# Post-norm residual update, output store and score masking reworked to shorten dependent chains

A Trainium2 kernel in raw Bass, reviewed for correctness before it was run.

## The reference

~~~python
import jax, jax.numpy as jnp
from jax import lax
import numpy as np
D_MODEL = 1024
BATCH = 1
SEQ = 256
DEPTH = 2
CHUNK = 64
Q_BLOCK = 128
RMS_EPS = 1e-6
ROPE_THETA = 10000.0
NEG_INF = -1e30
A_HEADS = 16
A_KV_HEADS = 2
A_GROUP = A_HEADS // A_KV_HEADS
A_HEAD_DIM = 64
A_WINDOW = 128
A_WIN_CHUNKS = A_WINDOW // CHUNK
B_HEADS = 8
B_Q_LORA = 384
B_KV_LORA = 256
B_NOPE = 64
B_ROPE = 32
B_V = 64
B_QK = B_NOPE + B_ROPE
D_FF = 4 * D_MODEL
IN_SPLITS = (A_HEADS * A_HEAD_DIM, A_KV_HEADS * A_HEAD_DIM, A_KV_HEADS * A_HEAD_DIM,
             B_Q_LORA, B_KV_LORA + B_ROPE, D_MODEL, D_MODEL)
IN_COLS = sum(IN_SPLITS)
IN_OFFSETS = tuple(int(v) for v in np.cumsum(IN_SPLITS)[:-1])
kernel_name = "hybrid_swa_sink_mla_gated_encoder"
def rms_norm(x, g):
    xf = x.astype(jnp.float32)
    y = xf * lax.rsqrt(jnp.mean(xf * xf, axis=-1, keepdims=True) + RMS_EPS)
    return (y * g.astype(jnp.float32)).astype(x.dtype)
def rope_angles(positions, dim):
    inv_freq = ROPE_THETA ** (-jnp.arange(0, dim, 2, dtype=jnp.float32) / dim)
    ang = positions.astype(jnp.float32)[..., None] * inv_freq
    return jnp.cos(ang), jnp.sin(ang)
def apply_rope(x, cos, sin):
    c = cos[:, :, None, :]
    s = sin[:, :, None, :]
    xf = x.astype(jnp.float32)
    x1, x2 = jnp.split(xf, 2, axis=-1)
    return jnp.concatenate([x1 * c - x2 * s, x2 * c + x1 * s], axis=-1).astype(x.dtype)
def swa_sink_attention(q, k, v, sinks):
    B, S = q.shape[:2]
    n_chunks = S // CHUNK
    qc = q.reshape(B, n_chunks, CHUNK, A_KV_HEADS, A_GROUP, A_HEAD_DIM)
    def band(t):
        tc = t.reshape(B, n_chunks, CHUNK, A_KV_HEADS, A_HEAD_DIM)
        tp = jnp.pad(tc, ((0, 0), (A_WIN_CHUNKS - 1, 0), (0, 0), (0, 0), (0, 0)))
        return jnp.concatenate([tp[:, j:j + n_chunks] for j in range(A_WIN_CHUNKS)], axis=2)
    kb = band(k)
    vb = band(v)
    key_chunk = (jnp.arange(n_chunks)[:, None] - (A_WIN_CHUNKS - 1)
                 + jnp.repeat(jnp.arange(A_WIN_CHUNKS), CHUNK)[None, :])
    valid = key_chunk >= 0
    scale = A_HEAD_DIM ** -0.5
    s = jnp.einsum('bcqkgd,bcskd->bckgqs', qc, kb).astype(jnp.float32) * scale
    s = jnp.where(valid[None, :, None, None, None, :], s, NEG_INF)
    sink = sinks.astype(jnp.float32).reshape(A_KV_HEADS, A_GROUP)[None, None, :, :, None, None]
    logits = jnp.concatenate([s, jnp.broadcast_to(sink, s.shape[:-1] + (1,))], axis=-1)
    p = jax.nn.softmax(logits, axis=-1)[..., :-1].astype(v.dtype)
    o = jnp.einsum('bckgqs,bcskd->bcqkgd', p, vb)
    return o.reshape(B, S, A_HEADS * A_HEAD_DIM)
def mla_attention(q, k, v):
    B, S = q.shape[:2]
    n_blocks = S // Q_BLOCK
    qb = q.reshape(B, n_blocks, Q_BLOCK, B_HEADS, B_QK).transpose(1, 0, 2, 3, 4)
    key_chunk = jnp.arange(S) // CHUNK
    scale = B_QK ** -0.5
    def block(args):
        qi, i = args
        s = jnp.einsum('bqhd,bkhd->bhqk', qi, k).astype(jnp.float32) * scale
        q_chunk = (i * Q_BLOCK + jnp.arange(Q_BLOCK)) // CHUNK
        mask = key_chunk[None, :] <= q_chunk[:, None]
        s = jnp.where(mask[None, None], s, NEG_INF)
        p = jax.nn.softmax(s, axis=-1).astype(v.dtype)
        return jnp.einsum('bhqk,bkhd->bqhd', p, v)
    o = lax.map(block, (qb, jnp.arange(n_blocks)))
    return o.transpose(1, 0, 2, 3, 4).reshape(B, S, B_HEADS * B_V)
def hybrid_layer(x, cos_a, sin_a, cos_b, sin_b, g_mix_pre, g_mix_post, g_mlp_pre, g_mlp_post,
                 w_in, b_gate, sinks, q_norm, kv_norm, w_uq, w_ukv, w_oa, w_ob, w_out,
                 w_mlp_in, w_mlp_out):
    B, S = x.shape[:2]
    u = rms_norm(x, g_mix_pre)
    proj = u @ w_in
    qa, ka, va, cq, ckv, ga, gb = jnp.split(proj, IN_OFFSETS, axis=-1)
    qa = apply_rope(qa.reshape(B, S, A_HEADS, A_HEAD_DIM), cos_a, sin_a)
    ka = apply_rope(ka.reshape(B, S, A_KV_HEADS, A_HEAD_DIM), cos_a, sin_a)
    va = va.reshape(B, S, A_KV_HEADS, A_HEAD_DIM)
    y_a = swa_sink_attention(qa, ka, va, sinks)
    cq = rms_norm(cq, q_norm)
    qb = (cq @ w_uq).reshape(B, S, B_HEADS, B_QK)
    q_nope, q_pe = jnp.split(qb, [B_NOPE], axis=-1)
    qb = jnp.concatenate([q_nope, apply_rope(q_pe, cos_b, sin_b)], axis=-1)
    c_kv, k_pe = jnp.split(ckv, [B_KV_LORA], axis=-1)
    c_kv = rms_norm(c_kv, kv_norm)
    kv = (c_kv @ w_ukv).reshape(B, S, B_HEADS, B_NOPE + B_V)
    k_nope, vb = jnp.split(kv, [B_NOPE], axis=-1)
    k_pe = apply_rope(k_pe[:, :, None, :], cos_b, sin_b)
    kb = jnp.concatenate([k_nope, jnp.broadcast_to(k_pe, (B, S, B_HEADS, B_ROPE))], axis=-1)
    y_b = mla_attention(qb, kb, vb)
    gate_a = jax.nn.sigmoid(ga + b_gate[0])
    gate_b = jax.nn.sigmoid(gb + b_gate[1])
    mixed = gate_a * (y_a @ w_oa) + gate_b * (y_b @ w_ob)
    x = x + rms_norm(mixed @ w_out, g_mix_post)
    h = rms_norm(x, g_mlp_pre)
    h = jnp.square(jax.nn.relu(h @ w_mlp_in)) @ w_mlp_out
    return x + rms_norm(h, g_mlp_post)
def setup_inputs(seed: int = 0) -> dict:
    key = jax.random.key(seed)
    ks = jax.random.split(key, 24)
    def w(k, shape, fan_in):
        return jax.random.normal(k, shape, jnp.float32) * fan_in ** -0.5
    def gain(k, n):
        return 1.0 + 0.05 * jax.random.normal(k, (DEPTH, n), jnp.float32)
    x = jax.random.normal(ks[0], (BATCH, SEQ, D_MODEL), jnp.float32)
    positions = jnp.broadcast_to(jnp.arange(SEQ, dtype=jnp.int32)[None, :], (BATCH, SEQ))
    return {
        "x": x,
        "positions": positions,
        "g_mix_pre": gain(ks[1], D_MODEL),
        "g_mix_post": gain(ks[2], D_MODEL),
        "g_mlp_pre": gain(ks[3], D_MODEL),
        "g_mlp_post": gain(ks[4], D_MODEL),
        "w_in": w(ks[5], (DEPTH, D_MODEL, IN_COLS), D_MODEL),
        "b_gate": 0.1 * jax.random.normal(ks[6], (DEPTH, 2, D_MODEL), jnp.float32),
        "sinks": 0.5 * jax.random.normal(ks[7], (DEPTH, A_HEADS), jnp.float32),
        "q_norm": gain(ks[8], B_Q_LORA),
        "kv_norm": gain(ks[9], B_KV_LORA),
        "w_uq": w(ks[10], (DEPTH, B_Q_LORA, B_HEADS * B_QK), B_Q_LORA),
        "w_ukv": w(ks[11], (DEPTH, B_KV_LORA, B_HEADS * (B_NOPE + B_V)), B_KV_LORA),
        "w_oa": w(ks[12], (DEPTH, A_HEADS * A_HEAD_DIM, D_MODEL), A_HEADS * A_HEAD_DIM),
        "w_ob": w(ks[13], (DEPTH, B_HEADS * B_V, D_MODEL), B_HEADS * B_V),
        "w_out": w(ks[14], (DEPTH, D_MODEL, D_MODEL), D_MODEL),
        "w_mlp_in": w(ks[15], (DEPTH, D_MODEL, D_FF), D_MODEL),
        "w_mlp_out": w(ks[16], (DEPTH, D_FF, D_MODEL), D_FF),
    }
def reference(x, positions, g_mix_pre, g_mix_post, g_mlp_pre, g_mlp_post, w_in, b_gate, sinks,
              q_norm, kv_norm, w_uq, w_ukv, w_oa, w_ob, w_out, w_mlp_in, w_mlp_out):
    cos_a, sin_a = rope_angles(positions, A_HEAD_DIM)
    cos_b, sin_b = rope_angles(positions, B_ROPE)
    for l in range(DEPTH):
        x = hybrid_layer(x, cos_a, sin_a, cos_b, sin_b,
                         g_mix_pre[l], g_mix_post[l], g_mlp_pre[l], g_mlp_post[l],
                         w_in[l], b_gate[l], sinks[l], q_norm[l], kv_norm[l],
                         w_uq[l], w_ukv[l], w_oa[l], w_ob[l], w_out[l],
                         w_mlp_in[l], w_mlp_out[l])
    return x
_drawn_inputs = setup_inputs
def setup_inputs(seed=0):
    import zlib
    import numpy as np
    out = dict(_drawn_inputs(seed))
    spreads = {}
    factors = {'sinks': 8.0}
    for name, (base, spread) in spreads.items():
        noise = np.random.default_rng([zlib.crc32(name.encode()), seed]).standard_normal(out[name].shape)
        drawn = base * np.exp(spread * noise) if base else spread * noise
        out[name] = __import__('jax').numpy.asarray(drawn.astype(out[name].dtype))
    for name, factor in factors.items():
        out[name] = (out[name] * factor).astype(out[name].dtype)
    return out
~~~

## The kernel before

This version passed the check below.

Parts that the change does not touch are left out, as marked.

~~~python
from contextlib import ExitStack
import concourse.bass as bass
import numpy as np
from concourse import mybir
F32 = mybir.dt.float32
F32R = mybir.dt.float32r
I32 = mybir.dt.int32
BF16 = mybir.dt.bfloat16
ALU = mybir.AluOpType
ACT = mybir.ActivationFunctionType
AX = mybir.AxisListType.X
P = 128
D = 1024
SEQ = 256
DEPTH = 2
CHUNK = 64
TT = SEQ // P
KD = D // P
EPS = 1e-6
THETA = 10000.0
NEG = -1e30
AH, AKV, AD = 16, 2, 64
AG = AH // AKV
BH, BQL, BKL, BN, BR, BV = 8, 384, 256, 64, 32, 64
BQK = BN + BR
DFF = 4 * D
COL = 512
KQ, KV = BQL // P, BKL // P
C_Q, C_KV, C_CQ = 0, AH * AD, AH * AD + 2 * AKV * AD
C_CKV = C_CQ + BQL
C_GATE = C_CKV + BKL + BR
SCALE_A = AD ** -0.5
SCALE_B = BQK ** -0.5
NGAIN = KD + KD + KQ + KV
G_PRE, G_MLP, G_QN, G_KVN = 0, KD, 2 * KD, 2 * KD + KQ
GAINS = ((G_PRE, KD), (G_MLP, KD), (G_QN, KQ), (G_KVN, KV))
LOADS = (
# ... lines 38 to 41 left out
NL = len(LOADS)
NP = 2 * NL
RAW = 4
RING = 4
MJ = DFF // COL
L_MLP = 32
L_LOOP = L_MLP + 6
LOOP_J = MJ - 3
# ... lines 50 to 54 left out
QUANTA = ([("A", 0, g, h, 4) for g in range(AKV) for h in (0, 4)]
          + [("A", 1, g, h, 2) for g in range(AKV) for h in (0, 2, 4, 6)]
          + [("B", 0, 0, h, 4) for h in (0, 4)] + [("B", 1, 0, h, 2) for h in (0, 2, 4, 6)])
NQ = len(QUANTA)
NSTEP = NQ + 2
P_STEP = 28
YLAST = [1, 3, 7, 11, 13, 17]
NY = len(YLAST)
EXTRA = {1: [("qA", 1, 0)], 2: [("qA", 1, 1)],
# ... lines 64 to 77 left out
FILLS = fill_order()
NF = len(FILLS)
FILL = {name: i for i, name in enumerate(FILLS)}
HI_KINDS = ("x", "cq", "ckv", "y", "mix", "xm", "h")
HI_FILL = {name: i for i, name in enumerate(f for f in FILLS if f[0] in HI_KINDS)}
NHI = len(HI_FILL)
assert NF % 2 == 0
PROJ = {n: i for i, n in enumerate(("kv", "q0", "q1", "uq0", "uq1", "ukv0", "ukv1"))}
POOL_ROPED = {n: i for i, n in enumerate(("kA", "kpe", "q", "qB"))}
GATED = {n: i for i, n in enumerate(("g0", "g1", "g2", "g3", "oa0", "ob0", "oa1", "ob1"))}
SUMS = {n: i for i, n in enumerate((s, t) for s in ("x", "cq", "ckv", "mixpost", "xm", "mlppost") for t in range(TT))}
NSUM = len(SUMS)
SUM_PARTS = [(n, h) for n in SUMS for h in range(2 if n[0] in ("mixpost", "mlppost") else 1)]
NPART = len(SUM_PARTS)
WIDTH = {"x": D, "cq": BQL, "ckv": BKL, "mixpost": D, "xm": D, "mlppost": D}
class Pos:
    def __init__(self, l, j=None):
        self.l, self.j = l, j
    def count(self, per_layer, n, per_j=0):
        value = self.l * per_layer + n
        return value if self.j is None else value + self.j * per_j
class Steps:
    def __init__(self, eng, sem, per_layer=0, per_j=0):
        self.eng, self.sem, self.per_layer, self.per_j, self.n, self.pos = eng, sem, per_layer, per_j, 0, None
    def link(self, instruction):
        instruction.then_inc(self.sem, 1)
        self.n += 1
        self.eng.wait_ge(self.sem, self.n if self.pos is None else self.pos.count(self.per_layer, self.n, self.per_j))
def build(nc, x_d, pos_d, g_mix_pre, g_mix_post, g_mlp_pre, g_mlp_post, w_in, b_gate, sinks_d, q_norm,
          kv_norm, w_uq, w_ukv, w_oa, w_ob, w_out, w_mlp_in, w_mlp_out, out_d):
    ctx = ExitStack()
    with ctx:
        def sb(name, shape, dt=F32):
            return ctx.enter_context(nc.sbuf_tensor(name, shape, dt))
        def sem(name):
            return ctx.enter_context(nc.semaphore(name))
# ... lines 114 to 164 left out
        acc = [ctx.enter_context(nc.psum_tensor(f"acc{i}", [P, COL], F32)) for i in range(4)]
        sc = [ctx.enter_context(nc.psum_tensor(f"sc{i}", [P, COL], F32)) for i in range(2)]
        tp = [ctx.enter_context(nc.psum_tensor(f"tp{i}", [P, COL], F32)) for i in range(2)]
# ... lines 168 to 199 left out
        gains_turned = sem("gains_turned")
        gains_now = sem("gains_now")
        sinks_loaded = sem("sinks_loaded")
        bias_loaded = sem("bias_loaded")
        post_loaded = sem("post_loaded")
        pos_loaded = sem("pos_loaded")
        ident_ready = sem("ident_ready")
        consts_ready = sem("consts_ready")
        tables_ready = sem("tables_ready")
        freq_ready = sem("freq_ready")
        angles = sem("angles")
        sines = sem("sines")
        vec_step = sem("vec_step")
        pool_step = sem("pool_step")
        act_step = sem("act_step")
        stored = [sem(f"stored{t}") for t in range(TT)]
        def raw_view(p):
            n, N = p // 2, LOADS[p // 2][2]
            k0, k1 = piece_rows(p)
            return raw[:, n % RAW, k0 * N:k1 * N]
        def split_view(buf, p):
            k0, k1 = piece_rows(p)
            return buf[:, p % RING, 0:(k1 - k0) * LOADS[p // 2][2]]
        def stationary(name):
            kind = name[0]
            if kind in ("x", "xm"):
                _, t, h = name
                return s1_hi, s1_lo, 4 * h, 4, t
            if kind == "cq":
                return s2_hi, s2_lo, 0, KQ, name[1]
            if kind == "y":
# ... lines 231 to 268 left out
        def _(sp):
            sp.dma_start(pos_i[:, :], pos_d[0].rearrange("(t p) -> p t", p=P),
                         allow_slow_non_contiguous=True).then_inc(pos_loaded, 16)
            sp.dma_start(x[:, 0, :], x_d[0, 0:P, :]).then_inc(x_loaded[0], 16)
            for src, (c, n) in zip((g_mix_pre, g_mlp_pre, q_norm, kv_norm), GAINS):
                sp.dma_start(gain_rows[DEPTH * c:DEPTH * (c + n), :],
                             src.rearrange("l (k p) -> (l k) p", p=P)).then_inc(gains_loaded, 16)
            def raw_free(pos, n):
                sp.wait_ge(lo_ready, pos.count(NP, 2 * n + 2, 8))
            def load(pos, n, src, wait=True):
                _, nk, N = LOADS[n]
                if wait:
                    raw_free(pos, n)
                sp.dma_start(raw[:, n % RAW, 0:nk * N].rearrange("p (k n) -> p k n", k=nk),
                             src.rearrange("(k p) n -> p k n", p=P)).then_inc(raw_full[n % RAW], 16)
            with sp.Fori(0, DEPTH) as l:
                pos = Pos(l)
                w = w_in[l]
                n = 0
                for c0, N in ((C_CQ, BQL), (C_CKV, BKL + BR), (C_KV, 2 * AKV * AD), (0, COL), (COL, COL)):
                    for h in range(2):
                        if n == 6:
                            raw_free(pos, n)
                            sp.dma_start(sink_in[:, :], sinks_d[l].partition_broadcast(P)).then_inc(sinks_loaded, 16)
                        load(pos, n, w[h * COL:(h + 1) * COL, c0:c0 + N], wait=n != 6)
                        n += 1
# ... lines 295 to 302 left out
                for c in range(4):
                    if c == 3:
                        for i, src in enumerate((g_mix_post, g_mlp_post)):
                            sp.dma_start(post_g[:, i, :], src[l].partition_broadcast(P)).then_inc(post_loaded, 16)
                    for h in range(2):
                        load(pos, n, w[h * COL:(h + 1) * COL, C_GATE + c * COL:C_GATE + (c + 1) * COL])
# ... lines 309 to 318 left out
                    for c in range(2):
                        load(pos, n + c, w_mlp_out[l][bass.ts(j, COL), c * COL:(c + 1) * COL])
                mlp_in(pos, n, 0)
                mlp_in(pos, n + 2, 1)
                mlp_out(pos, n + 4, 0)
                with sp.Fori(0, LOOP_J) as j:
                    here = Pos(l, j)
                    mlp_in(here, L_LOOP, j + 2)
                    mlp_out(here, L_LOOP + 2, j + 1)
                n = L_LOOP + 4 * LOOP_J
                mlp_in(pos, n, MJ - 1)
                mlp_out(pos, n + 2, MJ - 2)
                mlp_out(pos, n + 4, MJ - 1)
                assert n + 6 == NL
            for t in range(TT):
                sp.wait_ge(x_ready[t], 2 + 4 * DEPTH)
                sp.dma_start(out_d[0, t * P:(t + 1) * P, :], x[:, t, :]).then_inc(stored[t], 16)
            for t in range(TT):
                sp.wait_ge(stored[t], 16)
        @block.gpsimd
        def _(pool):
            g = nc.gpsimd
            steps = Steps(pool, pool_step)
            inv = np.float32(THETA) ** (-np.arange(0, AD, 2, dtype=np.float32) / np.float32(AD))
            for i in range(AD // 2):
                ins = g.memset(freq[:, i:i + 1], float(inv[i]))
            ins.then_inc(freq_ready, 1)
            pool.wait_ge(freq_ready, 1)
            steps.link(g.memset(ident[:, :], 0.0))
            g.affine_select(out=ident[:, :], in_=ident[:, :], compare_op=ALU.not_equal, fill=1.0,
                            base=0, pattern=[[-1, P]], channel_multiplier=1).then_inc(ident_ready, 1)
            pool.wait_ge(ident_ready, 1)
            for i, value in enumerate([EPS, -0.5, D ** -0.5]):
                ins = g.memset(norm_k[:, i], value)
            steps.link(ins)
            sel, mk = chunk_of[:, :].bitcast(F32), mask[:, :, :].bitcast(F32)
            steps.link(g.memset(sel, 0.0))
            steps.link(g.memset(mk, 0.0))
            for half in range(2):
                r = 2 * 32 * half
                steps.link(g.memset(sel[r:r + 1, 0:CHUNK], 1.0))
                steps.link(g.memset(sel[r + 32:r + 33, CHUNK:P], 1.0))
                steps.link(g.memset(mk[r:r + 1, 0, CHUNK:P], NEG))
                steps.link(g.memset(mk[r:r + 1, 1:3, P + CHUNK:2 * P], NEG))
                g.memset(mk[r + 32:r + 33, 1, CHUNK:P], NEG).then_inc(consts_ready, 1)
                pool.wait_ge(consts_ready, half + 1)
            pool.wait_ge(sines, 2)
            steps.link(g.tensor_tensor(cost[:, :, :], turns[:, :, :], turns[:, :, :], ALU.mult))
            steps.link(g.tensor_scalar(cost[:, :, :], cost[:, :, :], -2.0, 1.0, ALU.mult, ALU.add))
            g.tensor_scalar(sint[:, :, 0, :], sint[:, :, 1, :], -1.0, None, ALU.mult).then_inc(tables_ready, 1)
            pool.wait_ge(tables_ready, 1)
            def to_rstd(pos, name):
                c = SUMS[name]
                v = var[:, c:c + 1]
                pool.wait_ge(sums_ready, pos.count(NPART, SUM_PARTS.index((name, 0)) + 1))
                steps.link(g.tensor_tensor(v, sums[:, 0, c:c + 1], norm_k[:, 0], ALU.add))
                if (name, 1) in SUM_PARTS:
                    pool.wait_ge(sums_ready, pos.count(NPART, SUM_PARTS.index((name, 1)) + 1))
                    steps.link(g.tensor_tensor(v, v, sums[:, 1, c:c + 1], ALU.add))
                if name[0] == "mlppost":
                    t = name[1]
                    steps.link(g.tensor_tensor(v, v, norm_k[:, 1], ALU.pow))
                    g.tensor_tensor(rstd[:, c:c + 1], v, rstd2[:, t:t + 1], ALU.mult).then_inc(rstd_ready, 1)
                else:
                    g.tensor_tensor(rstd[:, c:c + 1], v, norm_k[:, 1], ALU.pow).then_inc(rstd_ready, 1)
            def pool_rope(q, heads, half, t, stride, copies=None):
                return rope(g, steps, gate_a[:, 1, 0:COL], q, heads, half, t, stride, copies)
            def square(pos, j):
                for t in range(TT):
                    pool.wait_ge(relu_done, pos.count(TT * MJ, TT * j + t + 1, TT))
                    if j > 1:
                        pool.wait_ge(h_split, pos.count(TT * (MJ - 1), TT * (j - 2) + t + 1, TT))
                    g.tensor_tensor(tok[:, t, 0:COL], k_b[:, t, 0:COL], k_b[:, t, 0:COL], ALU.mult).then_inc(h_ready, 1)
            origin = steps.n
            with pool.Fori(0, DEPTH) as l:
                pos = Pos(l)
                steps.per_layer = 35
                steps.pos, first = pos, steps.n
                for t in range(TT):
                    to_rstd(pos, ("x", t))
                for t in range(TT):
                    to_rstd(pos, ("cq", t))
                for t in range(TT):
                    to_rstd(pos, ("ckv", t))
                for t in range(TT):
                    pool.wait_ge(proj_out, pos.count(14, 2 * PROJ["kv"] + t + 1))
                    pool_rope(kv_a[:, t, 0:AKV * AD].rearrange("p (h c d) -> p h c d", h=AKV, c=2), AKV, AD // 2, t, 1)\
                        .then_inc(pool_roped, 1)
                    pool.wait_ge(pool_roped, pos.count(8, t + 1))
                for t in range(TT):
                    pool.wait_ge(latent_out, pos.count(2 * TT, TT + t + 1))
                    kp = latent[:, t, BQL + BKL:BQL + BKL + BR]
# ... lines 411 to 433 left out
                c = SUMS[("xm", 0)]
                pool.wait_ge(rstd_ready, pos.count(NSUM, c + 2))
                steps.link(g.tensor_tensor(rstd2[:, :], rstd[:, c:c + TT], rstd[:, c:c + TT], ALU.mult))
                g.tensor_tensor(rstd2_mean[:, :], rstd2[:, :], norm_k[:, 2].to_broadcast([P, TT]), ALU.mult)\
                    .then_inc(rstd2_ready, 1)
                square(pos, 0)
                square(pos, 1)
# ... lines 441 to 447 left out
        def _(act):
# ... lines 449 to 457 left out
            def hi(pos, upto):
                while state[0] <= upto:
                    p = state[0]
                    n = p // 2
                    if p % 2 == 0:
                        act.wait_ge(raw_full[n % RAW], pos.count(16 * NL // RAW, 16 * (n // RAW + 1), 16))
                    act.wait_ge(piece_used, pos.count(NP, p + 1, 8))
                    s.copy(split_view(w_hi, p), raw_view(p)).then_inc(hi_ready, 1)
                    state[0] += 1
            def turned_hi(pos, name, per_j=0):
# ... lines 468 to 481 left out
                if col is None:
                    s.activation(dst, src, ACT.Copy, scale=0.5 if kind == "mix" else 1.0).then_inc(tp_hi, 1)
                    return
                for k in range(nk):
                    ins = s.activation(dst[:, k, :], src[:, k, :], ACT.Copy, scale=gain[:, col + k:col + k + 1])
                ins.then_inc(tp_hi, 1)
            def sum_squares(name, part, src):
                c = SUMS[name]
                scale = rstd2_mean[:, name[1]:name[1] + 1] if name[0] == "mlppost" else WIDTH[name[0]] ** -0.5
                return s.activation(squares[:, name[1], part * COL:part * COL + src.free_size()], src, ACT.Square,
                                    scale=scale, accum_out=sums[:, part, c:c + 1])
            def sum_x(pos, name, at):
                act.wait_ge(x_loaded[name[1]], 16)
                act.wait_ge(x_ready[name[1]], pos.count(4, at))
                sum_squares(name, 0, x[:, name[1], :]).then_inc(sums_ready, 1)
            def rs(name):
                c = SUMS[name]
                return rstd[:, c:c + 1]
            def wait_rstd(pos, name):
                act.wait_ge(rstd_ready, pos.count(NSUM, SUMS[name] + 1))
            def used(pos, p, per_j=8):
                act.wait_ge(piece_used, pos.count(NP, RING + p + 1, per_j))
            def post_sums(pos, name, p, between=None):
                t = name[1]
                for c in range(2):
                    if t == 0:
                        act.wait_ge(tile0_done, pos.count(4, (0 if name[0] == "mixpost" else 2) + c + 1))
                    else:
                        used(pos, p - 2 + 2 * c)
                    sum_squares(name, c, acc[2 * c + t][:, :]).then_inc(sums_ready, 1)
                    if c == 0 and between is not None:
                        hi(pos, between)
            def relu(pos, j, p, banks):
                used(pos, p)
                for t in range(TT):
                    if j > 0:
                        act.wait_ge(h_ready, pos.count(TT * MJ, TT * (j - 1) + t + 1, TT))
                    s.activation(k_b[:, t, 0:COL], banks[t][:, :], ACT.Relu).then_inc(relu_done, 1)
            def h_hi_of(pos, j, k0, p):
                if p is not None:
                    used(pos, p)
                for b in range(2):
                    act.wait_ge(h_ready, pos.count(TT * MJ, TT * j + b + 1, TT))
                    s.copy(s2_hi[:, k0 + 2 * b:k0 + 2 * b + 2, :], bank_of_h(tok, b)).then_inc(h_hi, 1)
            def exps(pos, i):
                kind, t, g, h, n = QUANTA[i]
# ... lines 528 to 538 left out
            with act.Fori(0, DEPTH) as l:
# ... lines 540 to 560 left out
                for t in range(TT):
                    if t == 0:
                        s.activation(v_tail[:, :], acc[0][CHUNK:P, AKV * AD:2 * AKV * AD], ACT.Copy,
                                     scale=rstd[CHUNK:P, SUMS[("x", 0)]:SUMS[("x", 0)] + 1])
                    s.activation(kv_a[:, t, :], acc[t][:, 0:2 * AKV * AD], ACT.Copy, scale=rs(("x", t))).then_inc(proj_out, 1)
                turned_hi(pos, ("cq", 0))
                turned_hi(pos, ("cq", 1))
                for c, p in ((0, 15), (1, 19)):
                    hi(pos, p + 3)
                    used(pos, p)
                    for t in range(TT):
                        s.activation(q_of_group(t, c), acc[2 * (1 - c) + t][:, :].rearrange("p (h d) -> p h d", h=AG), ACT.Copy,
                                     scale=rs(("x", t))).then_inc(proj_out, 1)
                    if c == 0:
                        turned_hi(pos, ("ckv",))
                for t in range(TT):
                    wait_rstd(pos, ("ckv", t))
                for c, p in ((0, 21), (1, 23)):
                    hi(pos, p + 3)
                    used(pos, p)
                    for t in range(TT):
                        s.activation(gate_b[:, t, c * BQL:(c + 1) * BQL], acc[2 * (1 - c) + t][:, 0:BQL], ACT.Copy,
                                     scale=rs(("cq", t))).then_inc(proj_out, 1)
                for c, p in ((0, 25), (1, 27)):
                    hi(pos, p + 3)
                    used(pos, p)
                    for t in range(TT):
# ... lines 588 to 590 left out
                        s.activation(kd, src[:, :, 0:BN], ACT.Copy, scale=rs(("ckv", t)))
                        s.activation(vd, src[:, :, BN:BN + BV], ACT.Copy, scale=rs(("ckv", t))).then_inc(proj_out, 1)
                for i in range(NSTEP):
                    for name in EXTRA.get(i - 1, []):
# ... lines 595 to 655 left out
                hi(pos, NP - 1)
                act.wait_ge(rstd2_ready, pos.count(1, 1))
                post_sums(pos, ("mlppost", 0), NP - 1)
                post_sums(pos, ("mlppost", 1), NP - 1)
        @block.vector
        def _(dve):
# ... lines 662 to 692 left out
            def lo(pos, upto):
                while state[0] <= upto:
                    p = state[0]
                    dve.wait_ge(hi_ready, pos.count(NP, p + 1, 8))
                    v.tensor_tensor(split_view(w_lo, p), raw_view(p), split_view(w_hi, p).bitcast(F32), ALU.subtract)\
                        .then_inc(lo_ready, 1)
                    state[0] += 1
            def turned_lo(pos, name):
# ... lines 701 to 720 left out
                elif col is None:
                    v.tensor_tensor(dst, src, hiv, ALU.subtract).then_inc(tp_done, 1)
                else:
                    for k in range(nk):
# ... lines 725 to 727 left out
                    ins.then_inc(tp_done, 1)
            def h_lo_of(pos, j, k0):
                for b in range(2):
                    dve.wait_ge(h_hi, pos.count(TT * (MJ - 1), TT * (j - 1) + b + 1, TT))
# ... lines 732 to 758 left out
            def turned(pos, name):
                turned_lo(pos, name) if name[0] in HI_KINDS else turned_copy(pos, name)
            def used(pos, p):
                dve.wait_ge(piece_used, pos.count(NP, RING + p + 1))
            def rs(name):
                c = SUMS[name]
                return rstd[:, c:c + 1]
            def wait_rstd(pos, name):
                dve.wait_ge(rstd_ready, pos.count(NSUM, SUMS[name] + 1))
            def row_maxima(pos, i):
                kind, t, g, h, n = QUANTA[i]
                n, w, skip = quantum_shape(i)
                c = q_col(i)
                dve.wait_ge(scores_ready, pos.count(NQ, i + 1))
                steps.link(v.tensor_reduce(row_max[:, c:c + n],
                                           sc[i % 2][:, :].rearrange("p (h k) -> p h k", h=n)[:, :, skip:w], AX, ALU.max))
# ... lines 775 to 778 left out
                else:
                    v.tensor_scalar(neg_m[:, c:c + n], row_max[:, c:c + n], -SCALE_B, None, ALU.mult).then_inc(neg_max, 1)
                if i in YLAST[:4]:
                    yi = YLAST.index(i)
# ... lines 783 to 786 left out
            def normalise(pos, yi):
# ... lines 788 to 799 left out
                v.tensor_tensor(dst.rearrange("p (h d) -> p h d", h=8),
                                acc[2 + yi % 2][:, :].rearrange("p (h d) -> p h d", h=8),
                                denom[:, c].unsqueeze(2).to_broadcast([P, 8, 64]), ALU.mult).then_inc(y_out, 1)
            def gate_logits(pos, c):
                used(pos, P_STEP + 4 * c + 3)
                if c == 0:
                    dve.wait_ge(pool_roped, pos.count(8, 8))
                    dve.wait_ge(bias_loaded, pos.count(16, 16))
                gt = gate_a if c < 2 else gate_b
                for t in range(TT):
                    v.scalar_tensor_tensor(out=gt[:, t, (c % 2) * COL:(c % 2 + 1) * COL], in0=acc[t][:, :],
                                           scalar=rs(("x", t)), in1=bias_g[:, c * COL:(c + 1) * COL],
                                           op0=ALU.mult, op1=ALU.add).then_inc(gated_out, 1)
            def gated(pos, p, gt, c, banks):
                used(pos, p)
                for t in range(TT):
                    view = gt[:, t, c * COL:(c + 1) * COL]
                    v.scalar_tensor_tensor(out=view, in0=view, scalar=1.0, in1=banks[t][:, :], op0=ALU.add,
                                           op1=ALU.mult).then_inc(gated_out, 1)
            def update_x(pos, name, which):
                t = name[1]
                wait_rstd(pos, name)
                for c in range(2):
                    cols = slice(c * COL, (c + 1) * COL)
                    steps.link(v.scalar_tensor_tensor(out=probs[:, c, :], in0=acc[2 * c + t][:, :], scalar=rs(name),
                                                      in1=post_g[:, which, cols], op0=ALU.mult, op1=ALU.mult))
                    v.tensor_tensor(x[:, t, cols], x[:, t, cols], probs[:, c, :], ALU.add).then_inc(x_ready[t], 1)
                dve.wait_ge(x_ready[t], pos.count(4, 4 + 2 * which))
            state = [0]
            with dve.Fori(0, DEPTH) as l:
                pos = Pos(l)
                state[0] = 0
                steps.pos, first = pos, steps.n
                steps.per_layer = 40
                dve.wait_ge(gains_now, pos.count(1, 1))
                lo(pos, 1)
                turned(pos, ("x", 0, 0))
                turned(pos, ("x", 0, 1))
                lo(pos, 3)
                turned(pos, ("x", 1, 0))
                turned(pos, ("x", 1, 1))
                for n0, (c0, N, pair, p) in enumerate(((0, BQL, 0, 3), (BQL, BKL + BR, 1, 7))):
                    lo(pos, p + 3)
                    if n0 == 0:
                        for t in range(TT):
                            wait_rstd(pos, ("x", t))
                    used(pos, p)
                    for t in range(TT):
                        v.tensor_scalar(latent[:, t, c0:c0 + N], acc[2 * pair + t][:, 0:N], rs(("x", t)), None,
                                        ALU.mult).then_inc(latent_out, 1)
                lo(pos, 14)
                turned(pos, ("cq", 0))
# ... lines 852 to 881 left out
                dve.wait_ge(tanh_done, pos.count(4 * TT, 4 * TT))
                gated(pos, p - 1, gate_a, 0, acc[0:2])
                normalise(pos, 5)
                lo(pos, p + 4)
                turned(pos, ("y", 5))
                lo(pos, 53 + 1)
                gated(pos, 51, gate_b, 0, acc[0:2])
                lo(pos, 55 + 1)
                turned(pos, ("mix", 0, 0))
                turned(pos, ("mix", 0, 1))
                gated(pos, 53, gate_a, 1, sc)
                gated(pos, 55, gate_b, 1, acc[2:4])
                lo(pos, 57 + 3)
                turned(pos, ("mix", 1, 0))
                turned(pos, ("mix", 1, 1))
                lo(pos, 63)
                dve.wait_ge(post_loaded, pos.count(32, 32))
                update_x(pos, ("mixpost", 0), 0)
                lo(pos, 65)
                turned(pos, ("xm", 0, 0))
                turned(pos, ("xm", 0, 1))
                update_x(pos, ("mixpost", 1), 0)
                lo(pos, 67)
                turned(pos, ("xm", 1, 0))
                turned(pos, ("xm", 1, 1))
                dve.wait_ge(tp_done, pos.count(NF, 2 + FILL[("xm", 1, 1)] + 1))
                v.tensor_copy(gain[:, :], gain_all[:, l + 1, :]).then_inc(gains_now, 1)
                lo(pos, 72)
                for t in range(TT):
                    turned(pos, ("h", t))
                lo(pos, 79)
                base = 2 * L_LOOP
                with dve.Fori(0, LOOP_J) as j:
                    here = Pos(l, j)
                    lo(here, base + 4)
                    h_lo_of(here, 1, 0)
                    lo(here, base + 11)
                base += 8 * LOOP_J
                state[0] = base + 4
                lo(pos, base + 4)
                h_lo_of(pos, MJ - 2, 0)
                lo(pos, base + 8)
                h_lo_of(pos, MJ - 1, 4)
                lo(pos, NP - 1)
                update_x(pos, ("mlppost", 0), 1)
                update_x(pos, ("mlppost", 1), 1)
                assert steps.n - first == steps.per_layer, steps.n - first
        @block.tensor
        def _(pe):
            mm = nc.tensor.matmul
            pe.sem_inc(piece_used, RING)
            pe.wait_ge(ident_ready, 1)
            pe.wait_ge(gains_loaded, 16 * len(GAINS))
            n = DEPTH * NGAIN
            nc.tensor.transpose(sc[0][:, 0:n], gain_rows[:, :], ident[0:n, 0:n]).then_inc(gains_turned, 1)
            def turn(pos, name, blocks, per_j=0):
                b = bank(name)
                pe.wait_ge(tp_done, pos.count(NF, FILL[name] + 1, 2))
                for i, src in reversed(list(enumerate(blocks))):
                    rows = src.free_size()
                    ins = nc.tensor.transpose(b[0:rows, i * P:(i + 1) * P], src, ident[:, :])
                ins.then_inc(tp_full, 1)
            def turned(pos, name, per_j=0):
                pe.wait_ge(tp_done, pos.count(NF, 2 + FILL[name] + 1, 2))
            def product(pos, p, k0, stat, banks, start=False, stop=False, tiles=(0, 1), release=True, mark=None):
                a, b = piece_rows(p)
                N = LOADS[p // 2][2]
                h, low = stat
                pe.wait_ge(lo_ready, pos.count(NP, 2 * RAW + p + 1, 8))
                wh = split_view(w_hi, p).rearrange("p (k n) -> p k n", k=b - a)
                wl = split_view(w_lo, p).rearrange("p (k n) -> p k n", k=b - a)
# ... lines 953 to 965 left out
            def turn_x(pos, kind, t):
                pe.wait_ge(x_loaded[t], 16)
                for h in range(2):
                    pe.wait_ge(x_ready[t], pos.count(4, (2 if kind == "xm" else 0) + h + 1))
                    turn(pos, (kind, t, h), [x[:, t, (4 * h + k) * P:(4 * h + k + 1) * P] for k in range(4)])
            def first_product(pos, p0, kind):
                N = LOADS[p0 // 2][2]
                def part(t, xs, ws, pieces, first=False, last=False, release=False):
                    for i in pieces:
                        w = split_view(ws, p0 + i).rearrange("p (k n) -> p k n", k=2)
                        if ws is w_lo:
                            pe.wait_ge(lo_ready, pos.count(NP, 2 * RAW + p0 + i + 1))
                        elif xs is s1_hi:
                            if i % 2 == 0:
                                pe.wait_ge(tp_hi, pos.count(NHI, HI_FILL[(kind, t, i // 2)] + 1))
                            pe.wait_ge(hi_ready, pos.count(NP, p0 + i + 1))
                        for k in range(2):
                            ins = mm(acc[t][:, 0:N], xs[:, 2 * i + k, t * P:(t + 1) * P], w[:, k, :],
# ... lines 984 to 991 left out
                turn_x(pos, kind, 1)
                part(0, s1_hi, w_lo, range(2, 4), last=True)
                part(1, s1_hi, w_hi, range(4), first=True)
                part(1, s1_hi, w_lo, range(4))
                turned(pos, (kind, 1, 1))
                part(1, s1_lo, w_hi, range(4), last=True, release=True)
            def turn_h0(pos):
                for t in range(TT):
                    pe.wait_ge(h_ready, pos.count(TT * MJ, t + 1))
                    turn(pos, ("h", t), [tok[:, t, k * P:(k + 1) * P] for k in range(4)])
            def scores(pos, i):
                kind, t, g, h, n = QUANTA[i]
                n, w, skip = quantum_shape(i)
                if i >= 2:
                    pe.wait_ge(probs_ready, pos.count(NQ, i - 1))
                r0, r1 = (64 * g, 64 * g + 64) if kind == "A" else (0, P)
                which = 0 if t == 0 else (1 if kind == "A" else 2)
                b = sc[i % 2]
                view = b[:, :].rearrange("p (h k) -> p h k", h=n)[:, :, skip:w]
                mk = mask[r0:r1, which, skip:w].unsqueeze(1).to_broadcast([r1 - r0, n, w - skip])
                mm(view, chunk_of[r0:r1, :], mk, start=True, stop=False)
                for a in range(n):
                    if kind == "A":
                        q = qT_a[r0:r1, h + a, t * P:(t + 1) * P]
                        k = kT_a[r0:r1, skip:w]
                    else:
                        q = qT_b[:, h + a, t * P:(t + 1) * P]
                        k = kT_b[:, h + a, 0:w]
                    ins = mm(b[:, a * w + skip:(a + 1) * w], q, k, start=False, stop=(a == n - 1))
                ins.then_inc(scores_ready, 1)
            def turn_probs(pos, i):
                n, w, skip = quantum_shape(i)
                pe.wait_ge(probs_ready, pos.count(NQ, i + 1))
                blocks = []
                for b in range(w // P):
                    for a in range(n):
                        blocks.append(probs[:, i % 2, a * w + b * P + (skip if b == 0 else 0):a * w + (b + 1) * P])
                turn(pos, ("P", i), blocks)
            def values(pos, i):
                kind, t, g, h, n = QUANTA[i]
                n, w, skip = quantum_shape(i)
                yi = first_of_y(i)
                turned(pos, ("P", i))
                if i == 0 or i - 1 in YLAST:
                    if yi >= 2:
                        pe.wait_ge(y_out, pos.count(NY, yi - 1))
                y = acc[2 + yi % 2]
                for a in range(n):
                    for b in range(w // P):
# ... lines 1041 to 1068 left out
            with pe.Fori(0, DEPTH) as l:
# ... lines 1070 to 1142 left out
                turned(pos, ("mix", 1, 1))
                def finish(pos, p, k0, stat):
                    for t in range(TT):
                        for i in range(4):
# ... lines 1147 to 1149 left out
                def mlp_in(pos, p, between=None):
                    for i in range(4):
                        if i == 2 and between is not None:
                            between()
                        pe.wait_ge(lo_ready, pos.count(NP, 2 * RAW + p + i + 1, 8))
                        wh, wl = (split_view(w, p + i).rearrange("p (k n) -> p k n", k=2) for w in (w_hi, w_lo))
                        for f in range(4):
# ... lines 1157 to 1163 left out
                def h_is_split(pos, j):
                    pe.wait_ge(h_split, pos.count(TT * (MJ - 1), TT * j, TT))
                def mlp_out(pos, p, start=False):
                    for i in range(4):
                        product(pos, p + i, 0, s2, pair[i // 2], start and i % 2 == 0)
# ... lines 1169 to 1186 left out
_INS = ["x", "positions", "g_mix_pre", "g_mix_post", "g_mlp_pre", "g_mlp_post", "w_in", "b_gate", "sinks",
        "q_norm", "kv_norm", "w_uq", "w_ukv", "w_oa", "w_ob", "w_out", "w_mlp_in", "w_mlp_out"]
def kernel(**inputs):
# ... lines 1190 to 1193 left out
    for name in _INS:
        a = np.ascontiguousarray(inputs[name])
        arrays["in_" + name] = a
        args.append(nc.dram_tensor("in_" + name, a.shape, mybir.dt.from_np(a.dtype), kind="ExternalInput").ap())
    out = nc.dram_tensor("out_x", (1, SEQ, D), F32, kind="ExternalOutput").ap()
# ... lines 1199 to 1202 left out
~~~

## The change

The change shortens the chain that ends each residual update. VectorE multiplies the PSUM result by the post-norm gain as soon as the matmuls finish, while ScalarE is still summing squares. Only one fused multiply-add into `x` then remains after `rstd` arrives, and the `rstd2` factor moves from GpSimd into the early product. The final store goes out in column halves, and the attention mask becomes a smaller matmul issued after the head scores, covering only the half-blocks that can be masked.

~~~diff
--- before.py
+++ after.py
@@ -211,9 +211,9 @@
         sines = sem("sines")
         vec_step = sem("vec_step")
         pool_step = sem("pool_step")
         act_step = sem("act_step")
-        stored = [sem(f"stored{t}") for t in range(TT)]
+        stored = [sem(f"stored{i}") for i in range(2 * TT)]
         def raw_view(p):
             n, N = p // 2, LOADS[p // 2][2]
             k0, k1 = piece_rows(p)
             return raw[:, n % RAW, k0 * N:k1 * N]
@@ -330,12 +330,14 @@
                 mlp_out(pos, n + 2, MJ - 2)
                 mlp_out(pos, n + 4, MJ - 1)
                 assert n + 6 == NL
             for t in range(TT):
-                sp.wait_ge(x_ready[t], 2 + 4 * DEPTH)
-                sp.dma_start(out_d[0, t * P:(t + 1) * P, :], x[:, t, :]).then_inc(stored[t], 16)
-            for t in range(TT):
-                sp.wait_ge(stored[t], 16)
+                for c in range(2):
+                    sp.wait_ge(x_ready[t], 4 * DEPTH + c + 1)
+                    cols = slice(c * COL, (c + 1) * COL)
+                    sp.dma_start(out_d[0, t * P:(t + 1) * P, cols], x[:, t, cols]).then_inc(stored[2 * t + c], 16)
+            for done in stored:
+                sp.wait_ge(done, 16)
         @block.gpsimd
         def _(pool):
             g = nc.gpsimd
             steps = Steps(pool, pool_step)
@@ -374,14 +376,9 @@
                 steps.link(g.tensor_tensor(v, sums[:, 0, c:c + 1], norm_k[:, 0], ALU.add))
                 if (name, 1) in SUM_PARTS:
                     pool.wait_ge(sums_ready, pos.count(NPART, SUM_PARTS.index((name, 1)) + 1))
                     steps.link(g.tensor_tensor(v, v, sums[:, 1, c:c + 1], ALU.add))
-                if name[0] == "mlppost":
-                    t = name[1]
-                    steps.link(g.tensor_tensor(v, v, norm_k[:, 1], ALU.pow))
-                    g.tensor_tensor(rstd[:, c:c + 1], v, rstd2[:, t:t + 1], ALU.mult).then_inc(rstd_ready, 1)
-                else:
-                    g.tensor_tensor(rstd[:, c:c + 1], v, norm_k[:, 1], ALU.pow).then_inc(rstd_ready, 1)
+                g.tensor_tensor(rstd[:, c:c + 1], v, norm_k[:, 1], ALU.pow).then_inc(rstd_ready, 1)
             def pool_rope(q, heads, half, t, stride, copies=None):
                 return rope(g, steps, gate_a[:, 1, 0:COL], q, heads, half, t, stride, copies)
             def square(pos, j):
                 for t in range(TT):
@@ -391,9 +388,9 @@
                     g.tensor_tensor(tok[:, t, 0:COL], k_b[:, t, 0:COL], k_b[:, t, 0:COL], ALU.mult).then_inc(h_ready, 1)
             origin = steps.n
             with pool.Fori(0, DEPTH) as l:
                 pos = Pos(l)
-                steps.per_layer = 35
+                steps.per_layer = 33
                 steps.pos, first = pos, steps.n
                 for t in range(TT):
                     to_rstd(pos, ("x", t))
                 for t in range(TT):
@@ -815,23 +812,34 @@
                 for t in range(TT):
                     view = gt[:, t, c * COL:(c + 1) * COL]
                     v.scalar_tensor_tensor(out=view, in0=view, scalar=1.0, in1=banks[t][:, :], op0=ALU.add,
                                            op1=ALU.mult).then_inc(gated_out, 1)
-            def update_x(pos, name, which):
+            def update_x(pos, name, which, p):
                 t = name[1]
+                for c in range(2):
+                    if t == 0:
+                        dve.wait_ge(tile0_done, pos.count(4, 2 * which + c + 1))
+                    else:
+                        used(pos, p - 2 + 2 * c)
+                    src, dst, gain_row = acc[2 * c + t][:, :], probs[:, c, :], post_g[:, which, c * COL:(c + 1) * COL]
+                    if name[0] == "mlppost":
+                        ins = v.scalar_tensor_tensor(out=dst, in0=src, scalar=rstd2[:, t:t + 1], in1=gain_row,
+                                                     op0=ALU.mult, op1=ALU.mult)
+                    else:
+                        ins = v.tensor_tensor(dst, src, gain_row, ALU.mult)
+                steps.link(ins)
                 wait_rstd(pos, name)
                 for c in range(2):
                     cols = slice(c * COL, (c + 1) * COL)
-                    steps.link(v.scalar_tensor_tensor(out=probs[:, c, :], in0=acc[2 * c + t][:, :], scalar=rs(name),
-                                                      in1=post_g[:, which, cols], op0=ALU.mult, op1=ALU.mult))
-                    v.tensor_tensor(x[:, t, cols], x[:, t, cols], probs[:, c, :], ALU.add).then_inc(x_ready[t], 1)
+                    v.scalar_tensor_tensor(out=x[:, t, cols], in0=probs[:, c, :], scalar=rs(name), in1=x[:, t, cols],
+                                           op0=ALU.mult, op1=ALU.add).then_inc(x_ready[t], 1)
                 dve.wait_ge(x_ready[t], pos.count(4, 4 + 2 * which))
             state = [0]
             with dve.Fori(0, DEPTH) as l:
                 pos = Pos(l)
                 state[0] = 0
                 steps.pos, first = pos, steps.n
-                steps.per_layer = 40
+                steps.per_layer = 36
                 dve.wait_ge(gains_now, pos.count(1, 1))
                 lo(pos, 1)
                 turned(pos, ("x", 0, 0))
                 turned(pos, ("x", 0, 1))
@@ -895,13 +903,13 @@
                 turned(pos, ("mix", 1, 0))
                 turned(pos, ("mix", 1, 1))
                 lo(pos, 63)
                 dve.wait_ge(post_loaded, pos.count(32, 32))
-                update_x(pos, ("mixpost", 0), 0)
+                update_x(pos, ("mixpost", 0), 0, 63)
                 lo(pos, 65)
                 turned(pos, ("xm", 0, 0))
                 turned(pos, ("xm", 0, 1))
-                update_x(pos, ("mixpost", 1), 0)
+                update_x(pos, ("mixpost", 1), 0, 63)
                 lo(pos, 67)
                 turned(pos, ("xm", 1, 0))
                 turned(pos, ("xm", 1, 1))
                 dve.wait_ge(tp_done, pos.count(NF, 2 + FILL[("xm", 1, 1)] + 1))
@@ -922,10 +930,11 @@
                 h_lo_of(pos, MJ - 2, 0)
                 lo(pos, base + 8)
                 h_lo_of(pos, MJ - 1, 4)
                 lo(pos, NP - 1)
-                update_x(pos, ("mlppost", 0), 1)
-                update_x(pos, ("mlppost", 1), 1)
+                dve.wait_ge(rstd2_ready, pos.count(1, 1))
+                update_x(pos, ("mlppost", 0), 1, NP - 1)
+                update_x(pos, ("mlppost", 1), 1, NP - 1)
                 assert steps.n - first == steps.per_layer, steps.n - first
         @block.tensor
         def _(pe):
             mm = nc.tensor.matmul
@@ -1006,20 +1015,22 @@
                     pe.wait_ge(probs_ready, pos.count(NQ, i - 1))
                 r0, r1 = (64 * g, 64 * g + 64) if kind == "A" else (0, P)
                 which = 0 if t == 0 else (1 if kind == "A" else 2)
                 b = sc[i % 2]
-                view = b[:, :].rearrange("p (h k) -> p h k", h=n)[:, :, skip:w]
-                mk = mask[r0:r1, which, skip:w].unsqueeze(1).to_broadcast([r1 - r0, n, w - skip])
-                mm(view, chunk_of[r0:r1, :], mk, start=True, stop=False)
+                k0 = w // P - 1 if kind == "B" else 0
+                nk = w // P - k0
+                view = b[:, :].rearrange("p (h k c) -> p h k c", h=n, c=P)[:, :, k0:, CHUNK:P]
+                mk = mask[r0:r1, which, 0:w].rearrange("p (k c) -> p k c", c=P)[:, k0:, CHUNK:P]\
+                    .unsqueeze(1).to_broadcast([r1 - r0, n, nk, CHUNK])
                 for a in range(n):
                     if kind == "A":
                         q = qT_a[r0:r1, h + a, t * P:(t + 1) * P]
                         k = kT_a[r0:r1, skip:w]
                     else:
                         q = qT_b[:, h + a, t * P:(t + 1) * P]
                         k = kT_b[:, h + a, 0:w]
-                    ins = mm(b[:, a * w + skip:(a + 1) * w], q, k, start=False, stop=(a == n - 1))
-                ins.then_inc(scores_ready, 1)
+                    mm(b[:, a * w + skip:(a + 1) * w], q, k, start=(a == 0), stop=False)
+                mm(view, chunk_of[r0:r1, :], mk, start=False, stop=True).then_inc(scores_ready, 1)
             def turn_probs(pos, i):
                 n, w, skip = quantum_shape(i)
                 pe.wait_ge(probs_ready, pos.count(NQ, i + 1))
                 blocks = []
~~~

## The check

The check is the build for the chip, then a run in the instruction-level simulator with its race detector on. The run must end, and the outputs must be finite and agree with the reference within bounds. The ways it can end:

A. it passes
B. a data race: two accesses to the same memory (SBUF, PSUM or DRAM) that nothing orders, a PSUM bank conflict among them
C. a semaphore race: a wait that different increments can meet, or an increment or clear that is not ordered with a wait and can change what the wait sees
D. deadlock or hang: instructions wait on each other for ever, whether the build finds the cycle, the simulator stops, or the run times out
E. NaN or inf turns up in an output or on the way
F. wrong values: finite, but they differ from the reference by more than the check allows
G. a read of memory that was never written or still holds another tile's data, or an access out of bounds
H. the build refuses the kernel: no space, an operand or instruction that the hardware rules do not allow, or a check of the builder such as low-precision accumulation
I. the chip stops the program with an error

## The review, before the run

**PSUM banks in `update_x` (least trusted).** Before the change, VectorE read `acc[2 * c + t]` only after `wait_rstd`. ScalarE's two sums of squares had therefore finished, since `rstd_ready` follows `sums_ready`.

Now VectorE waits on `tile0_done, pos.count(4, 2 * which + c + 1)`, or on `used(pos, p - 2 + 2 * c)` for tile 1. `post_sums` on ScalarE waits for the same counts: 1 and 2 for mixpost, 3 and 4 for mlppost, then pieces `p-2` and `p`. It reads the same bank with `sum_squares(name, c, acc[2 * c + t][:, :])`.

No semaphore orders the two readers for tile 0. At the layer's end both engines have drained `hi(NP - 1)` and `lo(NP - 1)`, and both block on `tile0_done` = 4l+3. One increment releases both onto `acc[0]`, each for 512 columns on all four quadrants. The values are only read, so no byte is corrupted in the ordinary sense. However, the Trainium skill's page "PSUM — Partial Sum Buffer" counts a ScalarE read against a VectorE read of one bank and quadrant as a collision. In all the visible code of the earlier version, two engines never read one bank unordered: `turned_lo` follows `tp_hi`, and the exponentials follow `neg_max`. The open question is whether the detector flags read against read.

**PE against these reads.** `tile0_done` c=0 releases `acc[0]` while PE goes on to `acc[2]`. For tile 1, piece `p-2` closes `acc[1]` while PE writes `acc[3]`. Later PE writes to `acc` follow `turn_x`, which waits on `x_ready`, and that is now incremented after both halves have been read. Safe.

**`probs` scratch.** It is written earlier than before, but after a PE signal that follows every probability transpose. The two products are closed by one `steps.link(ins)`; VectorE is in order, so the second completion covers the first. The closing `x_ready` wait protects `probs` from the next call.

**`rstd2`.** GpSimd writes it, links, then increments `rstd2_ready` from `rstd2_mean`. VectorE adds `dve.wait_ge(rstd2_ready, pos.count(1, 1))`. The next layer's rewrite needs that layer's xm sums, which lie behind these reads. Safe.

**Algebra.** The sums use `rstd2_mean`, so `rstd` is the inverse RMS of the scaled `h`. `acc * rstd2 * gain * rstd + x` equals the old product. Safe.

**Step counts.** VectorE loses one link in each of four calls, 40 − 4 = 36. GpSimd loses one in each of two, 35 − 2 = 33. Both match.

**Store.** `x_ready[t]` starts at 2, as the old final wait `2 + 4 * DEPTH` shows. With DEPTH 2 it stands at 8 before the last update, and the halves raise it to 9 and 10. The new waits are `4 * DEPTH + c + 1` = 9 and 10. Each DMA has its own semaphore. Safe.

**Scores.** Head 0 has `start=True`, clearing the bank's written bits on all quadrants. Other heads overwrite clear columns. The mask matmul then adds with `start=False`.
- t=0: n=4, w=128, view [128, 4, 1, 64], columns 64–127 of each head.
- A, t=1: n=2, w=256, view [128, 2, 2, 64], columns 64–127 and 192–255. With `skip` 64, the heads wrote 64–255, so every bit is set.
- B, t=1: k0=1, columns 192–255.

These are exactly the nonzero columns of `mask`. The broadcast shape [K, n, nk, 64] matches the view and has three free dimensions. `scores_ready` now hangs on the final matmul, so VectorE sees complete scores. A finite score plus −1e30 gives the same result in either order.

**Deadlock.** The new direct waits were already implied by `wait_rstd`, and GpSimd raises `rstd2_ready` before `square(pos, 0)`. No cycle.

**Legality.** Each VectorE operation has one PSUM input at most, and its SBUF operands start at partition 0. In-place `x` has identical input and output patterns.

The only suspicion no line closes is the shared bank read.

Chances: A 0.42, B 0.46, C 0.02, D 0.02, E 0.01, F 0.02, G 0.01, H 0.03, I 0.01.

Forecast: B

## The result

The version failed with a data race.

~~~text
PsumBankConflict: PSUM bank conflict (core 0): Activation READ(acc0) and the earlier DVE READ(acc0) both use PSUM bank 0, partitions 0-31, and nothing orders them: the earlier instruction is DVE instruction #238 and engine Activation is only synchronized with DVE instructions through #235. Two engines may not access one 2048-byte PSUM bank within the same 32-partition quadrant at the same time, reads included and whether or not their bytes overlap (here partitions 0-127 on DVE and 0-127 on Activation): the bank is one single-ported RAM per partition and the hardware does not arbitrate. On trn2 the NEFF runs to completion and NRT reports TRAINIUM_NC_ERROR_TYPE_PSUM_COLLISION (NRT_EXEC_COMPLETED_WITH_ERR, code 1004), a colliding read can return corrupted data and a colliding Activation or DVE write is mostly dropped; measured for every pairing of a PE write, an Activation read or write and a DVE read or write in one block, clean across quadrants and across banks. Order the two with a semaphore wait, or put them on different banks. (neuron-cc's scheduler fences such pairs, in a pass concourse does not run; Tile serializes the accesses to each PSUM bank.)
Prior Instruction I-2698 : DVE TensorTensor wait:S[tile0_done]>=R[DVE_tmp_2215] out=[dt.float32@probs_set:[[1024, 128], [1, 512]]] in=[dt.float32@acc0_set:[[512, 128], [1, 512]], dt.float32@post_g_set:[[2048, 128], [1, 512]]] op=AluOpType.mult 
Current Instruction I-1545 : ACT Activation wait:S[tile0_done]>=R[Activation_tmp_973] out=[dt.bfloat16@squares_set:[[2048, 128], [1, 512]], dt.float32@sums_set+6:[[24, 128], [1, 1]]] in=[dt.float32@acc0_set:[[512, 128], [1, 512]], 0, 0.03125, 0] func=ActivationFunctionType.Square  update:S[sums_ready]++1
~~~

## The repair

A later version passed the same check. Against the failing version:

~~~diff
--- before.py
+++ after.py
@@ -807,25 +807,22 @@
                     v.scalar_tensor_tensor(out=gt[:, t, (c % 2) * COL:(c % 2 + 1) * COL], in0=acc[t][:, :],
                                            scalar=rs(("x", t)), in1=bias_g[:, c * COL:(c + 1) * COL],
                                            op0=ALU.mult, op1=ALU.add).then_inc(gated_out, 1)
             def gated(pos, p, gt, c, banks):
                 used(pos, p)
                 for t in range(TT):
                     view = gt[:, t, c * COL:(c + 1) * COL]
                     v.scalar_tensor_tensor(out=view, in0=view, scalar=1.0, in1=banks[t][:, :], op0=ALU.add,
                                            op1=ALU.mult).then_inc(gated_out, 1)
-            def update_x(pos, name, which, p):
+            def update_x(pos, name, which):
                 t = name[1]
                 for c in range(2):
-                    if t == 0:
-                        dve.wait_ge(tile0_done, pos.count(4, 2 * which + c + 1))
-                    else:
-                        used(pos, p - 2 + 2 * c)
+                    dve.wait_ge(sums_ready, pos.count(NPART, SUM_PARTS.index((name, c)) + 1))
                     src, dst, gain_row = acc[2 * c + t][:, :], probs[:, c, :], post_g[:, which, c * COL:(c + 1) * COL]
                     if name[0] == "mlppost":
                         ins = v.scalar_tensor_tensor(out=dst, in0=src, scalar=rstd2[:, t:t + 1], in1=gain_row,
                                                      op0=ALU.mult, op1=ALU.mult)
                     else:
                         ins = v.tensor_tensor(dst, src, gain_row, ALU.mult)
                 steps.link(ins)
                 wait_rstd(pos, name)
                 for c in range(2):
@@ -898,23 +895,23 @@
                 turned(pos, ("mix", 0, 0))
                 turned(pos, ("mix", 0, 1))
                 gated(pos, 53, gate_a, 1, sc)
                 gated(pos, 55, gate_b, 1, acc[2:4])
                 lo(pos, 57 + 3)
                 turned(pos, ("mix", 1, 0))
                 turned(pos, ("mix", 1, 1))
                 lo(pos, 63)
                 dve.wait_ge(post_loaded, pos.count(32, 32))
-                update_x(pos, ("mixpost", 0), 0, 63)
+                update_x(pos, ("mixpost", 0), 0)
                 lo(pos, 65)
                 turned(pos, ("xm", 0, 0))
                 turned(pos, ("xm", 0, 1))
-                update_x(pos, ("mixpost", 1), 0, 63)
+                update_x(pos, ("mixpost", 1), 0)
                 lo(pos, 67)
                 turned(pos, ("xm", 1, 0))
                 turned(pos, ("xm", 1, 1))
                 dve.wait_ge(tp_done, pos.count(NF, 2 + FILL[("xm", 1, 1)] + 1))
                 v.tensor_copy(gain[:, :], gain_all[:, l + 1, :]).then_inc(gains_now, 1)
                 lo(pos, 72)
                 for t in range(TT):
                     turned(pos, ("h", t))
                 lo(pos, 79)
@@ -926,20 +923,20 @@
                     lo(here, base + 11)
                 base += 8 * LOOP_J
                 state[0] = base + 4
                 lo(pos, base + 4)
                 h_lo_of(pos, MJ - 2, 0)
                 lo(pos, base + 8)
                 h_lo_of(pos, MJ - 1, 4)
                 lo(pos, NP - 1)
                 dve.wait_ge(rstd2_ready, pos.count(1, 1))
-                update_x(pos, ("mlppost", 0), 1, NP - 1)
-                update_x(pos, ("mlppost", 1), 1, NP - 1)
+                update_x(pos, ("mlppost", 0), 1)
+                update_x(pos, ("mlppost", 1), 1)
                 assert steps.n - first == steps.per_layer, steps.n - first
         @block.tensor
         def _(pe):
             mm = nc.tensor.matmul
             pe.sem_inc(piece_used, RING)
             pe.wait_ge(ident_ready, 1)
             pe.wait_ge(gains_loaded, 16 * len(GAINS))
             n = DEPTH * NGAIN
             nc.tensor.transpose(sc[0][:, 0:n], gain_rows[:, :], ident[0:n, 0:n]).then_inc(gains_turned, 1)
~~~

## Why

The fault is in the reworked `update_x`. It moved the VectorE reads of `acc[2 * c + t]` ahead of `wait_rstd(pos, name)` and, inside that function, guarded them only with PE progress: `dve.wait_ge(tile0_done, pos.count(4, 2 * which + c + 1))` for tile 0, or `used(pos, p - 2 + 2 * c)` for tile 1. ScalarE's `post_sums` waits for the same PE progress, `act.wait_ge(tile0_done, ...)` or `used(pos, p - 2 + 2 * c)`. It then reads the same bank in `sum_squares(name, c, acc[2 * c + t][:, :])`. In the reported pair, one PE increment therefore releases two engines onto one bank, and neither waits for the other.

The message identifies the pair.
- The DVE instruction is a `TensorTensor` multiply from `acc0` and `post_g` at offset 0 into `probs`. That is the non-mlppost branch with `which` 0, `c` 0 and `t` 0.
- The Activation is a `Square` with scale 0.03125 = 1024 ** -0.5, accumulating into `sums` at offset 6. In `SUMS`, x, cq and ckv take entries 0 to 5, so entry 6 is `("mixpost", 0)`, part 0.
- Both instructions carry `wait:S[tile0_done]`.
- Activation is synchronised with DVE only through #235, and the DVE read is #238.

Each `acc` tile is [128, 512] fp32, a whole 2048-byte bank, and both instructions span partitions 0-127. They meet in every quadrant.

The version before had an order. ScalarE's read incremented `sums_ready`, GpSimd waited for both halves in `to_rstd` and incremented `rstd_ready`, and only then did VectorE pass `wait_rstd` and touch `acc`. The early product removed that chain without replacing it.

The line of the repair that matters is `dve.wait_ge(sums_ready, pos.count(NPART, SUM_PARTS.index((name, c)) + 1))`. The increment of `sums_ready` is attached to the reading activation itself, so VectorE starts on a half only when ScalarE has finished reading that half. With `NPART` = 16, mixpost tile 0 waits for 16l + 7 and 16l + 8. mlppost tile 1 waits for 16l + 15 and 16l + 16. `to_rstd` already uses the same `SUM_PARTS` positions.

PE's writes stay ordered before VectorE's read, because ScalarE waited for PE before it read. The direct PE waits could therefore go. No new cycle appears, since `wait_rstd` a few lines later already required both increments.

After the repair, VectorE may read one half while ScalarE reads the next, but that next half lies in another `acc` bank. This is a real ordering, so it cures the fault rather than hiding it. It covers all eight pairs of a layer: two norms, two tiles, two halves.

Dropping the parameter `p` and changing the four calls is tidying that follows from the new wait. The half-width stores, the step counts 33 and 36, the `rstd2` factor moved to VectorE, the `rstd2_ready` wait and the mask matmul placed last are unchanged in the version that passed. They had no part in the failure.

The message does not name the layer trip that raised it. It also does not show whether the other pairs overlapped in the failing run, because the message names one pair. What the later wait costs in time is not run.

## On a chip

It can do harm on a chip when the two reads overlap, and here one semaphore count releases both. The tool message and the Trainium skill's page "PSUM — Partial Sum Buffer" rest this on trn2 measurements: a ScalarE read against a VectorE read of one bank and quadrant raises `PSUM_COLLISION` (the run completes with status 1004) and mostly returns wrong data to the colliding readers. This kernel was not run on a chip.

## The review in hindsight

The review was right, in letter and in cause. The deciding step was to compare the new VectorE waits with those in `post_sums`, find the same counts, and state "No semaphore orders the two readers."

Two flaws are real. The sentence "The values are only read, so no byte is corrupted in the ordinary sense" understates the matter, because the page it goes on to cite says that colliding reads mostly return wrong data. It also left A at 0.42 over whether "the detector flags read against read", although the list of outcomes names a PSUM bank conflict under the data race and the page counts reads against reads.

It chose the layer's end as its worked example, with `tile0_done` = 4l+3. The run reported the mixpost pair at count 4l+1, which the review had named only as "1 and 2 for mixpost". Both pairs come from the same lines, so the diagnosis stands.

## What to carry to other kernels

When a PSUM read is moved earlier to shorten a chain, list every other engine that reads or writes that bank, and check what ordered them before the move. The removed wait may have been the only edge. Two readers that wait for the same producer count are not ordered with each other by that wait; on trn2, reads by two engines of one bank and quadrant at the same time count as a conflict. Let the second reader wait on a semaphore that the first reader's own instruction increments.
